# A change to a kernel

A Trainium2 kernel in Tile for eight cores. Each change is traced through the code before it is run; then its result is given, and at the end why.

## The inputs

From the reference program:

~~~python
D_MODEL = 1024
BATCH = 1
SEQ = 1024
DEPTH = 1
DEC_BATCH = 1
DEC_SEQ = 2048
PAST_LEN = 128
D_MIX = 2 * D_MODEL
D_FOURIER = D_MIX // 4
N_FGROUPS = 8
F_GROUP = D_FOURIER // N_FGROUPS
D_SSM = D_MIX - D_FOURIER
HEAD_DIM = 64
N_HEADS = D_SSM // HEAD_DIM
N_BC_GROUPS = 4
HEADS_PER_GROUP = N_HEADS // N_BC_GROUPS
D_STATE = 128
D_CONV = 5
CONV_PAD = D_CONV // 2
CONV_DIM = D_SSM + 2 * N_BC_GROUPS * D_STATE
CHUNK = 128
D_PLE = 256
D_IN_PROJ = 2 * D_FOURIER + D_SSM + CONV_DIM + 2 * N_HEADS
EPS = 1e-6
kernel_name = 'hybrid_fnet_ssd_bidir_encoder'
_drawn_inputs = setup_float32
def setup_float32(seed: int = 0) -> dict:
    key = jax.random.key(0)
    ks = jax.random.split(key, 20)
    nrm = jax.random.normal
    return {
        'x_prompt': nrm(ks[0], (BATCH, SEQ, D_MODEL), jnp.float32),
        'x_sample': nrm(ks[1], (DEC_BATCH, DEC_SEQ, D_MODEL), jnp.float32),
        'p_prompt': nrm(ks[2], (DEPTH, BATCH, SEQ, D_PLE), jnp.float32),
        'p_sample': nrm(ks[3], (DEPTH, DEC_BATCH, DEC_SEQ, D_PLE), jnp.float32),
        'norm_w': 1.0 + 0.02 * nrm(ks[4], (DEPTH, D_MODEL), jnp.float32),
        'w_in': nrm(ks[5], (DEPTH, D_MODEL, D_IN_PROJ), jnp.float32) * D_MODEL ** -0.5,
        'w_fmix': nrm(ks[6], (DEPTH, N_FGROUPS, F_GROUP, F_GROUP), jnp.float32) * F_GROUP ** -0.5,
        'conv_w': nrm(ks[7], (DEPTH, D_CONV, CONV_DIM), jnp.float32) * D_CONV ** -0.5,
        'conv_b': 0.02 * nrm(ks[8], (DEPTH, CONV_DIM), jnp.float32),
        'a_log_f': jnp.log(jax.random.uniform(ks[9], (DEPTH, N_HEADS), jnp.float32, 1.0, 16.0)),
        'a_log_b': jnp.log(jax.random.uniform(ks[10], (DEPTH, N_HEADS), jnp.float32, 1.0, 16.0)),
        'dt_bias_f': _dt_bias(ks[11]),
        'dt_bias_b': _dt_bias(ks[12]),
        'd_skip': 1.0 + 0.1 * nrm(ks[13], (DEPTH, N_HEADS), jnp.float32),
        'ssd_norm_w': 1.0 + 0.02 * nrm(ks[14], (DEPTH, D_SSM), jnp.float32),
        'w_out': nrm(ks[15], (DEPTH, D_MIX, D_MODEL), jnp.float32) * D_MIX ** -0.5,
        'w_ple_in': nrm(ks[16], (DEPTH, D_PLE, D_MODEL), jnp.float32) * D_PLE ** -0.5,
        'w_ple_gate': nrm(ks[17], (DEPTH, D_MODEL, D_MODEL), jnp.float32) * D_MODEL ** -0.5,
        'final_norm_w': 1.0 + 0.02 * nrm(ks[18], (D_MODEL,), jnp.float32),
    }
def setup_float32(seed=0):
    import zlib
    import numpy as np
    out = dict(_drawn_inputs(seed))
    spreads = {}
    factors = {'norm_w': 3.143,
     'conv_b': 9.105,
     'ssd_norm_w': 16.015,
     'final_norm_w': 8.399,
     'd_skip': 8.0}
    for name, (base, spread) in spreads.items():
        noise = np.random.default_rng([zlib.crc32(name.encode()), seed]).standard_normal(out[name].shape)
        drawn = base * np.exp(spread * noise) if base else spread * noise
        out[name] = __import__('jax').numpy.asarray(drawn.astype(out[name].dtype))
    for name, factor in factors.items():
        out[name] = (out[name] * factor).astype(out[name].dtype)
    return out
def setup_inputs():
    return {k: jnp.asarray(v).astype(jnp.bfloat16) for k, v in setup_float32(0).items()}
~~~

## The kernel

This version passes the check below.

~~~python
import numpy as np
import ml_dtypes
import concourse.bass as bass
import concourse.tile as tile
from concourse import mybir
BF = mybir.dt.bfloat16
F32 = mybir.dt.float32
ACTF = mybir.ActivationFunctionType
ALU = mybir.AluOpType
PSUM = bass.MemoryType.PSUM
EPS = 1e-6
ALLC = [list(range(8))]
def input_shard_spec():
    return {}
def _consts(nc):
    bf = ml_dtypes.bfloat16
    j = np.arange(128)[:, None]
    l = np.arange(128)[None, :]
    m = np.stack([(j <= l), (j >= l), (j > l), (j < l), (j == l), np.ones((128, 128))], 1)
    masks = nc.inline_tensor(m.astype(bf), name="c_masks")
    c = np.arange(4)[:, None, None]
    mm = np.arange(512)[None, :, None]
    k = np.arange(512)[None, None, :]
    th = 2 * np.pi * (((c + 4 * mm) * k) % 2048) / 2048.0
    t = np.stack([np.cos(th), np.sin(th)], 1)
    t = t.reshape(4, 2, 4, 128, 512).transpose(3, 0, 2, 1, 4)
    dft = nc.inline_tensor(np.ascontiguousarray(t).astype(bf), name="c_dft")
    tp = np.ascontiguousarray(t[:, :, 0:2, :, 0:512:2])
    dftp = nc.inline_tensor(tp.astype(bf), name="c_dftp")
    a = np.arange(64)
    ph = 2 * np.pi * ((a[:, None] * a[None, :]) % 64) / 64.0
    ch = np.concatenate([np.cos(ph), -np.sin(ph)], 1) / 8.0
    chan = nc.inline_tensor(ch.astype(np.float32).astype(bf), name="c_chan")
    return masks, dft, dftp, chan
def kernel(tc, ins, outs):
    nc = tc.nc
    V, S, G, T = nc.vector, nc.scalar, nc.gpsimd, nc.tensor
    seqs = [("x_prompt", "p_prompt", 1024, 0), ("x_sample", "p_sample", 2048, 1)]
    c_masks, c_dft, c_dftp, c_chan = _consts(nc)
    pid = nc.partition_id()
    grp = pid // 2
    from contextlib import ExitStack
    es = ExitStack()
    with es:
        const = es.enter_context(tc.sbuf_pool(name="const", bufs=1))
        ov = es.enter_context(tc.sbuf_pool(name="ov", bufs=1))
        work = es.enter_context(tc.sbuf_pool(name="work", bufs=2))
        psA = es.enter_context(tc.psum_pool(name="psA", bufs=2))
        psB = es.enter_context(tc.psum_pool(name="psB", bufs=2))
        psC = es.enter_context(tc.psum_pool(name="psC", bufs=2))
        psD = es.enter_context(tc.psum_pool(name="psD", bufs=2))
        KB = 1024
        W = ov.tile([128, 8, 774], BF, name="W", offset=56 * KB)
        win = ins["w_in"]
        xTs = {}
        def load_xT(o, b):
            xT = ov.tile([128, 8, 512], BF, name="xT", bufs=2, offset=69 * KB)
            nc.sync.dma_start_transpose(out=xT[:], in_=o.x[0, b * 512:(b + 1) * 512, :])
            xTs[o.q, b] = xT
        xtoks = {}
        def load_xtok(o, b, eng=None):
            for i in range(4):
                xt = xtoks[o.q, b, i] = const.tile([128, 1024], BF, name="xtok", bufs=4)
                (eng or nc.sync).dma_start(out=xt[:], in_=o.x[0, b * 512 + i * 128:b * 512 + (i + 1) * 128, :])
        def wseg(eng, o, n, src):
            eng.dma_start(out=W[:, :, o:o + n],
                          in_=win[0, :, bass.ds(src, n)].rearrange("(k p) n -> p k n", p=128))
        class Q:
            pass
        qs = []
        for q, (xn, pn, N, si) in enumerate(seqs):
            o = Q()
            o.x, o.p, o.N, o.nch, o.nb, o.q = ins[xn], ins[pn], N, N // 128, N // 512, q
            qs.append(o)
        P, M = qs
        normw = const.tile([128, 8], BF, name="normw")
        normwf = const.tile([128, 8], F32, name="normwf")
        masks = const.tile([128, 6, 128], BF, name="masks")
        U, LO, SUF, PRE, ID, ONE = [masks[:, i, :] for i in range(6)]
        nh = const.tile([128, 4], F32, name="nh")
        def wscale(lo, hi):
            for k in range(8):
                V.tensor_scalar(W[:, k, lo:hi], W[:, k, lo:hi], normwf[:, k:k + 1], None, ALU.mult)
        def load_start():
            load_xT(M, 0)
            nc.scalar.dma_start(out=normw[:], in_=ins["norm_w"][0, :].rearrange("(k p) -> p k", p=128),
                                allow_slow_non_contiguous=True)
            wseg(nc.scalar, 0, 128, 2560 + 192 * pid)
            load_xtok(M, 0, nc.scalar)
            nc.scalar.dma_start(out=masks[:], in_=c_masks[:])
            wseg(nc.sync, 128, 64, 2560 + 128 + 192 * pid)
            wseg(nc.sync, 192, 64, 512 + 64 * pid)
            wseg(nc.sync, 256, 128, 4096 + 128 * grp)
            wseg(nc.sync, 384, 128, 4608 + 128 * grp)
            wseg(nc.sync, 512, 192, 1024 + 192 * pid)
            wseg(nc.sync, 704, 64, 64 * pid)
            wseg(nc.sync, 768, 3, 5120 + 3 * pid)
            wseg(nc.sync, 771, 3, 5144 + 3 * pid)
            V.tensor_copy(normwf[:], normw[:])
            G.memset(nh[:], -0.5)
            setup_loads()
            wscale(0, 128)
            wscale(128, 256)
        dtb = Aneg = dsk = cwT = cbr = diag = Gm = None
        cwr = hv = wf = chan = None
        def setup_loads():
            nonlocal cwr, cbr, hv, wf, chan
            cwr = const.tile([5, 448], BF, name="cwr")
            cw = ins["conv_w"]
            cb = ins["conv_b"]
            csegs = [(0, 192, 192 * pid), (192, 128, 1536 + 128 * grp), (320, 128, 2048 + 128 * grp)]
            cbr = const.tile([1, 448], BF, name="cbr")
            for o, n, src in csegs:
                G.dma_start(out=cwr[:, o:o + n], in_=cw[0, :, bass.ds(src, n)])
                G.dma_start(out=cbr[:, o:o + n], in_=cb[0:1, bass.ds(src, n)])
            hv = const.tile([128, 15], BF, name="hv")
            for i, nm in enumerate(["dt_bias_f", "dt_bias_b", "a_log_f", "a_log_b", "d_skip"]):
                G.dma_start(out=hv[:, 3 * i:3 * i + 3],
                            in_=ins[nm][0:1, bass.ds(3 * pid, 3)].partition_broadcast(128))
            wf = const.tile([64, 64], BF, name="wf")
            G.dma_start(out=wf[:], in_=ins["w_fmix"][0, bass.ds(pid, 1), :, :].rearrange("o c d -> (o c) d"))
            chan = const.tile([64, 128], BF, name="chan")
            G.dma_start(out=chan[:], in_=c_chan[:])
        def setup1():
            nonlocal dtb, Aneg, dsk
            dtb = const.tile([128, 6], F32, name="dtb")
            V.tensor_copy(dtb[:], hv[:, 0:6])
            Aneg = const.tile([128, 6], F32, name="Aneg")
            S.activation(Aneg[:], hv[:, 6:12], ACTF.Exp)
            V.tensor_scalar(Aneg[:], Aneg[:], -1.0, None, ALU.mult)
            dsf = const.tile([128, 3], F32, name="dsf")
            V.tensor_copy(dsf[:], hv[:, 12:15])
            dsk = const.tile([128, 3, 128], BF, name="dsk")
            for h in range(3):
                V.tensor_scalar(dsk[:, h, :], ID, dsf[:, h:h + 1], None, ALU.mult)
        def setup2():
            nonlocal cwT, diag
            cwT = const.tile([128, 4, 6], F32, name="cwT")
            diag = const.tile([128, 4, 5, 128], BF, name="diag")
            for i, (o, n) in enumerate([(0, 128), (128, 64), (192, 128), (320, 128)]):
                pt = psB.tile([128, 2, 8], BF, tag="b", name="pt_cw")
                T.transpose(pt[0:n, 0, 0:5], cwr[:, o:o + n], masks[0:5, 4, 0:5])
                T.transpose(pt[0:n, 1, 0:1], cbr[:, o:o + n], masks[0:1, 4, 0:1])
                V.tensor_copy(cwT[0:n, i, 0:5], pt[0:n, 0, 0:5])
                V.tensor_copy(cwT[0:n, i, 5:6], pt[0:n, 1, 0:1])
                for k in range(5):
                    V.tensor_scalar(diag[0:n, i, k, 0:n], masks[0:n, 4, 0:n], cwT[0:n, i, k:k + 1], None, ALU.mult)
        buildG = None
        def setup3():
            nonlocal Gm, buildG
            pg = psB.tile([128, 128], F32, tag="b", name="pg")
            T.matmul(pg[64:128, 0:64], chan[:, 0:64], wf[:], start=True, stop=True)
            T.matmul(pg[64:128, 64:128], chan[:, 64:128], wf[:], start=True, stop=True)
            pgs = work.tile([128, 128], F32, name="ri")
            S.copy(pgs[64:128, :], pg[64:128, :])
            Gm = const.tile([128, 2, 4, 256], BF, name="Gm")
            lay = [[(0, 1), (0, 1), (1, 1), (1, 1)], [(0, 1), (1, 1), (1, 1), (0, -1)],
                   [(0, 1), (0, -1), (1, 1), (1, -1)], [(0, 1), (1, -1), (1, 1), (0, 1)]]
            def build():
                for q, N in enumerate((1024, 2048)):
                    for c in range(4):
                        for i, (w, sg) in enumerate(lay[c]):
                            G.tensor_scalar(Gm[64:128, q, c, 64 * i:64 * i + 64], pgs[64:128, 64 * w:64 * w + 64],
                                            float(sg) / float(np.sqrt(N)), None, ALU.mult)
                            yield 1
            buildG = build()
        dft = ov.tile([128, 4, 4, 2, 512], BF, name="dft", offset=0)
        dftp = const.tile([128, 4, 2, 2, 256], BF, name="dftp")
        wple = const.tile([128, 2, 1024], BF, name="wple")
        ssw = const.tile([128, 16], BF, name="ssw")
        fnw = const.tile([128, 1024], BF, name="fnw")
        L = {}
        def load_dft():
            for c in range(4):
                nc.sync.dma_start(out=dft[:, c], in_=c_dft[:, c])
            nc.sync.dma_start(out=dftp[:], in_=c_dftp[:])
        def load_small():
            G.memset(ssw[:], 1.0)
            snv = ins["ssd_norm_w"][0, :].rearrange("(r f) -> f r", f=192)
            sswv = ssw[:].rearrange("p (r two) -> p r two", two=2)
            nc.sync.dma_start(out=sswv[:, :, 0], in_=snv[0:128, :], allow_slow_non_contiguous=True)
            nc.sync.dma_start(out=sswv[0:64, :, 1], in_=snv[128:192, :], allow_slow_non_contiguous=True)
            nc.sync.dma_start(out=wple[:], in_=ins["w_ple_in"][0].rearrange("(k p) n -> p k n", p=128))
            nc.sync.dma_start(out=fnw[:], in_=ins["final_norm_w"][:].unsqueeze(0).partition_broadcast(128))
        def load_wout():
            wout = L["wout"] = ov.tile([128, 16, 1024], BF, name="wout", offset=0)
            wo = ins["w_out"]
            for r in range(8):
                b = 512 + 192 * r
                nc.sync.dma_start(out=wout[:, 2 * r, :], in_=wo[0, b:b + 128, :])
                nc.sync.dma_start(out=wout[0:64, 2 * r + 1, :], in_=wo[0, b + 128:b + 192, :])
                nc.sync.dma_start(out=wout[64:128, 2 * r + 1, :], in_=wo[0, 64 * r:64 * r + 64, :])
        def load_wgate():
            wgate = L["wgate"] = ov.tile([128, 8, 1024], BF, name="wgate", offset=32 * KB)
            nc.sync.dma_start(out=wgate[:], in_=ins["w_ple_gate"][0].rearrange("(k p) n -> p k n", p=128))
        for o in qs:
            q, N = o.q, o.N
            off = 32 * KB
            def big(shape, dt, name, nbytes):
                nonlocal off
                if q == 0:
                    return const.tile(shape, dt, name=name)
                t = ov.tile(shape, dt, name=name, offset=off)
                off += nbytes
                return t
            o.C = big([128, N], BF, f"C{q}", 2 * N)
            o.u = big([128, N + 4], BF, f"u{q}", 2 * N + 64)
            o.sz = big([128, o.nch, 256], BF, f"sz{q}", 512 * o.nch)
            o.Sb = big([128, o.nch, 192], BF, f"Sb{q}", 384 * o.nch)
            V.memset(o.u[:, 0:2], 0.0)
            V.memset(o.u[:, N + 2:N + 4], 0.0)
            o.dt = const.tile([128, o.nch, 6], F32, name=f"dt{q}")
            o.a = const.tile([128, o.nch, 6], BF, name=f"a{q}")
            o.ey = const.tile([128, o.nch, 6], F32, name=f"ey{q}")
            o.dec = const.tile([128, o.nch, 6], F32, name=f"dec{q}")
            o.hf = const.tile([128, 192], F32, name=f"hf{q}")
            o.hb = const.tile([128, 192], F32, name=f"hb{q}")
            o.ysend = const.tile([128, o.nch, 258], BF, name=f"ys{q}")
            o.B, o.xs, o.pr, o.rs, o.R = {}, {}, {}, {}, {}
        def sq1(o, b, i):
            if i == 0:
                o.rs[b] = work.tile([128, 4], F32, name="ss", bufs=3)
            xt = xtoks.pop((o.q, b, i))
            S.activation(xt[:], xt[:], ACTF.Square, accum_out=o.rs[b][:, i:i + 1])
        def rfin_a(o, b):
            ss = o.rs[b]
            rstd = work.tile([128, 4], F32, name="rstd", bufs=4)
            V.tensor_scalar(rstd[:], ss[:], 1.0 / 1024, EPS, ALU.mult, ALU.add)
            G.tensor_tensor(rstd[:], rstd[:], nh[:, 0:4], ALU.pow)
            rb = work.tile([128, 4, 128], BF, name="rb", bufs=1)
            for i in range(4):
                V.tensor_scalar(rb[:, i, :], ONE, rstd[:, i:i + 1], None, ALU.mult)
            o.rs[b] = (rstd, rb)
        def rfin_b(o, b):
            rstd, rb = o.rs[b]
            rp = psC.tile([128, 512], F32, tag="c", name="rp")
            for i in range(4):
                T.matmul(rp[:, i * 128:(i + 1) * 128], rb[:, i, :], ID, start=True, stop=True)
            rrow = const.tile([128, 512], F32, name="rrow", bufs=2)
            S.copy(rrow[:], rp[:])
            o.rs[b] = (rstd, rrow)
        def stats(o, b):
            for i in range(4):
                sq1(o, b, i)
            rfin_a(o, b)
            rfin_b(o, b)
        pend = []
        def flush():
            for dst, src in pend:
                S.copy(dst, src)
            pend.clear()
        def in_proj(o, b, early=None):
            xT = xTs[o.q, b]
            pr = o.pr[b] = const.tile([128, 3, 516], BF, name="projr", bufs=3)
            if b == 0:
                V.memset(pr[:, :, 0:2], 0.0)
            else:
                G.tensor_copy(pr[:, :, 0:2], o.pr[b - 1][:, :, 512:514])
            if b == o.nb - 1:
                V.memset(pr[:, :, 514:516], 0.0)
            pps = {}
            def mm(t):
                pp = pps[t] = psA.tile([128, 512], F32, tag="a", name="pp")
                for k in range(8):
                    T.matmul(pp[:], W[:, k, t * 128:(t + 1) * 128], xT[:, k, :], start=(k == 0), stop=(k == 7))
            def evac(t):
                dst = o.u[:, 2 + b * 512:2 + (b + 1) * 512] if t == 1 else pr[:, max(0, t - 1), 2:514]
                V.tensor_tensor(dst, pps[t][:], o.rs[b][1][:], ALU.mult)
            for t in range(4):
                if not (early and t < 2):
                    mm(t)
                elif t == 0:
                    mm(0)
                    mm(1)
                    early()
                evac(t)
                if t == 3 and b > 0:
                    G.tensor_copy(o.pr[b - 1][:, :, 514:516], pr[:, :, 2:4])
                yield 1
            rstd = o.rs[b][0]
            for i in range(4):
                c = b * 4 + i
                pp = psA.tile([128, 262], F32, tag="a", name="ppt")
                for k in range(8):
                    T.matmul(pp[:], xT[:, k, i * 128:(i + 1) * 128], W[:, k, 512:774], start=(k == 0), stop=(k == 7))
                S.activation(o.sz[:, c, :], pp[:, 0:256], ACTF.Silu, scale=rstd[:, i:i + 1])
                flush()
                V.scalar_tensor_tensor(o.dt[:, c, :], pp[:, 256:262], rstd[:, i:i + 1], dtb[:], ALU.mult, ALU.add)
                yield 1
        def softp(o, b):
            cs = slice(b * 4, b * 4 + 4)
            S.activation(o.dt[:, cs, :], o.dt[:, cs, :], ACTF.Softplus)
            V.tensor_tensor(o.a[:, cs, :], o.dt[:, cs, :],
                            Aneg[:].unsqueeze(1).to_broadcast([128, 4, 6]), ALU.mult)
        def conv(o, b):
            pr = o.pr[b]
            for t in range(2):
                pc = psB.tile([128, 512], F32, tag="b", name="pc")
                for k in range(5):
                    T.matmul(pc[:], diag[:, 2 + t, k, :], pr[:, 1 + t, k:k + 512],
                             start=(k == 0), stop=(k == 4))
                if t == 0:
                    o.B[b] = work.tile([128, 512], BF, name="Bc")
                    dst = o.B[b][:]
                else:
                    dst = o.C[:, b * 512:(b + 1) * 512]
                S.activation(dst, pc[:], ACTF.Silu, bias=cwT[:, 2 + t, 5:6])
                yield 1
            o.xs[b] = work.tile([128, 4, 192], BF, name="xs")
            for i in range(4):
                c = b * 4 + i
                pc = psB.tile([128, 192], F32, tag="b", name="pcx")
                T.matmul(pc[:], masks[0:1, 5, :], cbr[:, 0:192], start=True, stop=False, skip_group_check=True)
                for k in range(5):
                    T.matmul(pc[:, 0:128], pr[:, 0, i * 128 + k:i * 128 + k + 128], diag[:, 0, k, :],
                             start=False, stop=(k == 4), skip_group_check=True)
                for k in range(5):
                    T.matmul(pc[:, 128:192], o.u[0:64, c * 128 + k:c * 128 + k + 128], diag[0:64, 1, k, 0:64],
                             start=False, stop=(k == 4), skip_group_check=True)
                S.activation(o.xs[b][:, i, :], pc[:], ACTF.Silu)
                yield 1
        def mkR(o, c):
            R = o.R[c] = work.tile([128, 2, 3, 128], BF, name="R", bufs=3)
            for d, m in enumerate((U, LO)):
                G.tensor_tensor(R[:, d], m.unsqueeze(1).to_broadcast([128, 3, 128]),
                                o.a[:, c, 3 * d:3 * d + 3].unsqueeze(2).to_broadcast([128, 3, 128]), ALU.mult)
        def intra(o, b, nxt=None, fill=None, ahead=False):
            cs = slice(b * 4, b * 4 + 4)
            pd = psC.tile([128, 3, 4, 6], F32, tag="c", name="pd")
            for d, (m_in, m_ex) in enumerate([(U, SUF), (LO, PRE)]):
                hs = slice(3 * d, 3 * d + 3)
                T.matmul(pd[:, 0, :, hs], m_in, o.a[:, cs, hs], start=True, stop=True, skip_group_check=True)
                T.matmul(pd[:, 1, :, hs], m_ex, o.a[:, cs, hs], start=True, stop=True, skip_group_check=True)
            T.matmul(pd[:, 2], ONE, o.a[:, cs, :], start=True, stop=True, skip_group_check=True)
            S.activation(o.ey[:, cs, :], pd[:, 0], ACTF.Exp)
            S.activation(o.dec[:, cs, :], pd[:, 2], ACTF.Exp)
            wgt = work.tile([128, 4, 2, 6], BF, name="wgt")
            S.activation(wgt[:, :, 1, :], pd[:, 1], ACTF.Exp)
            V.tensor_tensor(wgt[:, :, 1, :], wgt[:, :, 1, :], o.dt[:, cs, :], ALU.mult)
            V.tensor_copy(wgt[:, :, 0, :], o.dt[:, cs, :])
            pb = psB.tile([128, 4, 128], BF, tag="b", name="pb")
            for i in range(4):
                c = b * 4 + i
                T.transpose(pb[:, i, :], o.B[b][:, i * 128:(i + 1) * 128], ID)
            Bt = work.tile([128, 4, 128], BF, name="Bt")
            S.copy(Bt[:], pb[:])
            pcb = psA.tile([128, 4, 128], F32, tag="a", name="pcb")
            for i in range(4):
                c = b * 4 + i
                T.matmul(pcb[:, i, :], o.B[b][:, i * 128:(i + 1) * 128], o.C[:, c * 128:(c + 1) * 128],
                         start=True, stop=True)
            cbm = work.tile([128, 4, 2, 128], BF, name="cbm")
            V.tensor_tensor(cbm[:], pcb[:].unsqueeze(2).to_broadcast([128, 4, 2, 128]),
                            masks[:, 0:2, :].unsqueeze(1).to_broadcast([128, 4, 2, 128]), ALU.mult)
            Es = {}
            def expo(i):
                c = b * 4 + i
                R = o.R.pop(c)
                pse = psC.tile([128, 3, 128], F32, tag="c", name="pse")
                T.matmul(pse[:], SUF, R[:, 0], start=True, stop=False)
                T.matmul(pse[:], PRE, R[:, 1], start=False, stop=True)
                E = Es[i] = work.tile([128, 3, 128], BF, name="E", bufs=3)
                S.activation(E[:], pse[:], ACTF.Exp)
            def chunk_a(i):
                c = b * 4 + i
                E = Es[i]
                GG = work.tile([128, 2, 3, 128], BF, name="GG")
                V.tensor_tensor(GG[:], E[:].unsqueeze(1).to_broadcast([128, 2, 3, 128]),
                                cbm[:, i].unsqueeze(2).to_broadcast([128, 2, 3, 128]), ALU.mult)
                XX = work.tile([128, 2, 6, 64], BF, name="XX")
                xsv = o.xs[b][:, i, :].rearrange("p (h d) -> p h d", h=3)
                for v, eng in ((1, G), (0, V)):
                    eng.tensor_tensor(XX[:, v].rearrange("p (d h) e -> p d h e", d=2),
                                      xsv.unsqueeze(1).to_broadcast([128, 2, 3, 64]),
                                      wgt[:, i, v].rearrange("p (d h) -> p d h", d=2).unsqueeze(3).to_broadcast([128, 2, 3, 64]),
                                      ALU.mult)
                return GG, XX
            def chunk_b(i, GG, XX):
                c = b * 4 + i
                pS = psD.tile([128, 384], F32, tag="d", name="pS")
                T.matmul(pS[:], Bt[:, i, :], XX[:, 1].rearrange("p h d -> p (h d)"), start=True, stop=True)
                pend.append((o.Sb[:, c, :], pS[:, 192:384]))
                if c > 0:
                    po = psC.tile([128, 3, 64], F32, tag="c", name="pof")
                    T.matmul(po[:].rearrange("p h d -> p (h d)"), o.C[:, c * 128:(c + 1) * 128], o.Hf[:], start=True, stop=True)
                py = psD.tile([128, 192], F32, tag="d", name="py")
                for h in range(3):
                    T.matmul(py[:, 64 * h:64 * h + 64], dsk[:, h, :], o.xs[b][:, i, 64 * h:64 * h + 64],
                             start=True, stop=False, skip_group_check=True)
                    for d in range(2):
                        T.matmul(py[:, 64 * h:64 * h + 64], GG[:, d, h, :], XX[:, 0, 3 * d + h, :],
                                 start=False, stop=(d == 1), skip_group_check=True)
                yd = o.ysend[:, c, 0:192]
                if c == 0:
                    V.memset(o.hf[:], 0.0)
                    S.copy(yd, py[:])
                else:
                    t = work.tile([128, 3, 64], BF, name="tf")
                    V.tensor_tensor(t[:], po[:], o.ey[:, c, 0:3].unsqueeze(2).to_broadcast([128, 3, 64]), ALU.mult)
                    V.tensor_tensor(yd, py[:], t[:].rearrange("p h d -> p (h d)"), ALU.add)
                if c < o.nch - 1:
                    for h in range(3):
                        hs = slice(64 * h, 64 * h + 64)
                        V.scalar_tensor_tensor(o.hf[:, hs], o.hf[:, hs], o.dec[:, c, h:h + 1], pS[:, hs],
                                               ALU.mult, ALU.add)
                    o.Hf = work.tile([128, 192], BF, name="Hf")
                    V.tensor_copy(o.Hf[:], o.hf[:])
            expo(0)
            for i in range(4):
                t3 = chunk_a(i)
                if i < 2:
                    mkR(o, b * 4 + i + 2)
                if ahead and i < 3:
                    expo(i + 1)
                    flush()
                if fill:
                    fill(i)
                if not ahead and i < 3:
                    expo(i + 1)
                flush()
                if nxt and i == 3:
                    rfin_a(*nxt)
                chunk_b(i, *t3)
                if nxt and i < 2:
                    sq1(*nxt, 2 * i)
                    sq1(*nxt, 2 * i + 1)
        def fourierZ(o):
            nkt = o.N // 512
            Z = o.Z = const.tile([128, 4, nkt, 256], BF, name="Z", tag="Z")
            for c in range(4):
                for kh in range(nkt // 2):
                    pz = psA.tile([128, 2, 256], F32, tag="a", name="pz")
                    for kt in range(2):
                        s0 = 2 + c + 512 * (2 * kh + kt)
                        T.matmul(pz[:, kt], o.u[64:128, s0:s0 + 509:4], Gm[64:128, o.q, c, :], start=True, stop=True)
                    if (c + kh) % 2:
                        S.copy(Z[:, c, 2 * kh:2 * kh + 2, :], pz[:])
                    else:
                        V.tensor_copy(Z[:, c, 2 * kh:2 * kh + 2, :], pz[:])
                    yield 1
        def fourierK(o):
            nkt = o.N // 512
            Z = o.Z
            tab = dft if nkt == 4 else dftp
            for j in range(nkt):
                pf = psB.tile([128, 256], F32, tag="b", name="pf")
                for half in range(2):
                    lst = [(c, kt, s) for c in ((0, 2), (1, 3))[half] for kt in range(nkt) for s in range(2)]
                    for n, (c, kt, s) in enumerate(lst):
                        k0 = 128 * j
                        T.matmul(pf[:, 128 * half:128 * half + 128],
                                 tab[:, c, kt, s, k0:k0 + 128],
                                 Z[:, c, kt, 128 * s:128 * s + 128],
                                 start=(n == 0), stop=(n == len(lst) - 1), skip_group_check=True)
                ri = work.tile([128, 128], F32, name="ri")
                S.copy(ri[:], pf[:, 128:256])
                yy = work.tile([128, 4, 64], F32, name="yy", bufs=1)
                V.tensor_tensor(yy[:, 0:2].rearrange("p a b -> p (a b)"), pf[:, 0:128], ri[:], ALU.add)
                V.tensor_tensor(yy[:, 2:4].rearrange("p a b -> p (a b)"), pf[:, 0:128], ri[:], ALU.subtract)
                V.tensor_tensor(o.ysend[:, j::nkt, 192:256], yy[:], o.sz[:, j::nkt, 192:256], ALU.mult)
                yield 1
        def hstep(o, c):
            if c <= 0:
                return
            if c == o.nch - 1:
                V.tensor_copy(o.hb[:], o.Sb[:, c, :])
            else:
                for h in range(3):
                    hs = slice(64 * h, 64 * h + 64)
                    V.scalar_tensor_tensor(o.hb[:, hs], o.hb[:, hs], o.dec[:, c, 3 + h:4 + h], o.Sb[:, c, hs],
                                           ALU.mult, ALU.add)
            o.Hb[c - 1] = work.tile([128, 192], BF, name="Hb", bufs=4)
            G.tensor_copy(o.Hb[c - 1][:], o.hb[:])
        def run(g, n=1000):
            for _ in range(n):
                if next(g, None) is None:
                    break
        def outputs(o, hi, lo):
            if hi == o.nch:
                o.Hb = {}
                hstep(o, hi - 1)
                hstep(o, hi - 2)
            for c in range(hi - 1, lo - 1, -1):
                ys = o.ysend[:, c, 0:192]
                hstep(o, c - 2)
                if c < o.nch - 1:
                    po = psD.tile([128, 3, 64], F32, tag="d", name="po")
                    T.matmul(po[:].rearrange("p h d -> p (h d)"), o.C[:, c * 128:(c + 1) * 128],
                             o.Hb.pop(c)[:], start=True, stop=True)
                    t = work.tile([128, 3, 64], BF, name="tb")
                    V.tensor_tensor(t[:], po[:], o.ey[:, c, 3:6].unsqueeze(2).to_broadcast([128, 3, 64]), ALU.mult)
                    V.tensor_tensor(ys, ys, t[:].rearrange("p h d -> p (h d)"), ALU.add)
                G.tensor_tensor(ys, ys, o.sz[:, c, 0:192], ALU.mult)
                yield 1
        def sumsq(o, hi, lo):
            for c in range(hi - 1, lo - 1, -1):
                sqs = work.tile([128, 192], BF, name="sqs")
                S.activation(sqs[:], o.ysend[:, c, 0:192], ACTF.Square,
                             accum_out=o.ysend[:, c, 256:258].bitcast(F32))
                yield 1
        def a2a(o, half, rnd):
            if rnd == 1:
                Y = work.tile([128, 8, 258], BF, name="Y", bufs=1)
            else:
                Y = ov.tile([128, 8, 258], BF, name="YA", offset=64 * KB)
            with tc.collective(replica_groups=ALLC, shared_outs=[Y[:]], sems=1) as cc:
                (recv,) = cc.sems
                inc = cc.remote_dma_broadcast_einops(Y[:].bitcast(mybir.dt.int32), o.ysend[:, 8 * half:8 * half + 8, :].bitcast(mybir.dt.int32), remote_sem=recv,
                                                     rearrange="R p S f -> S p R f")
                cc.wait_inc(recv, 16, acquire=[Y[:]])
            return Y
        def bload(o, half):
            xr = const.tile([128, 1024], BF, name="xtok", bufs=4)
            row = (8 * half + pid) * 128
            nc.sync.dma_start(out=xr[:], in_=o.x[0, bass.ds(row, 128), :])
            pr = work.tile([128, 256], BF, name="pr", bufs=2)
            nc.sync.dma_start(out=pr[:], in_=o.p[0, 0, bass.ds(row, 128), :])
            return xr, pr
        def body(late, o, half, Y, ld, tail=False):
            wout, wgate = L["wout"], L["wgate"]
            xr, pr = ld
            pT = late.tile([128, 2, 128], BF, name="pT", bufs=1)
            def trp():
                pt = psB.tile([128, 2, 128], BF, tag="b", name="ptP")
                for i in range(2):
                    T.transpose(pt[:, i, :], pr[:, 128 * i:128 * i + 128], ID)
                S.copy(pT[:], pt[:])
            if tail:
                trp()
            sv = Y[:, :, 256:258].bitcast(F32).rearrange("p (g t) o -> p g (t o)", t=2)
            gs = late.tile([128, 4], F32, name="gs")
            V.tensor_tensor(gs[:], sv[:, :, 0], sv[:, :, 1], ALU.add)
            V.tensor_scalar(gs[:], gs[:], 1.0 / 384, EPS, ALU.mult, ALU.add)
            G.tensor_tensor(gs[:], gs[:], nh[:, 0:4], ALU.pow)
            for r in range(8):
                V.tensor_scalar(Y[:, r, 0:192], Y[:, r, 0:192], gs[:, r // 2:r // 2 + 1], None, ALU.mult)
            yield 1
            YT = ov.tile([128, 16, 128], BF, name="YT", offset=69 * KB)
            h = ov.tile([128, 1024], F32, name="h", offset=73 * KB)
            hb = ov.tile([128, 1024], BF, name="hbf", tag="hbf", offset=79 * KB)
            phs = []
            def tr(q4):
                pt = psB.tile([128, 4, 128], BF, tag="b", name="ptY")
                for i in range(4):
                    kk = q4 * 4 + i
                    T.transpose(pt[:, i, :], Y[:, kk // 2, 128 * (kk % 2):128 * (kk % 2) + 128], ID)
                V.tensor_tensor(YT[:, q4 * 4:q4 * 4 + 4, :], pt[:],
                                ssw[:, q4 * 4:q4 * 4 + 4].unsqueeze(2).to_broadcast([128, 4, 128]), ALU.mult)
            def mm(n, k0, k1):
                if k0 == 0:
                    phs.append(psA.tile([128, 512], F32, tag="a", name="ph"))
                for k in range(k0, k1):
                    T.matmul(phs[n][:], YT[:, k, :], wout[:, k, 512 * n:512 * n + 512], start=(k == 0), stop=(k == 15))
            def res(n):
                ns = slice(512 * n, 512 * n + 512)
                V.tensor_tensor(h[:, ns], phs[n][:], xr[:, ns], ALU.add)
                S.copy(hb[:, ns], h[:, ns])
            def gate(n, k0, k1, ns):
                if k0 == 0:
                    pgs2.append(psA.tile([128, 512], F32, tag="a", name="pg2"))
                for k in range(k0, k1):
                    T.matmul(pgs2[n][:, 0:ns.stop - ns.start], hT[:, k, :], wgate[:, k, ns],
                             start=(k == 0), stop=(k == 7))
            def ple(n):
                pl = psC.tile([128, 512], F32, tag="c", name="pl")
                for k in range(2):
                    T.matmul(pl[:], pT[:, k, :], wple[:, k, 512 * n:512 * n + 512], start=(k == 0), stop=(k == 1))
                return pl
            def tanh(n, ns):
                w = ns.stop - ns.start
                gt = ov.tile([128, 512], F32, name="gt", offset=81 * KB)
                S.activation(gt[:, 0:w], pgs2[n][:, 0:w], ACTF.Tanh, scale=0.5)
                return gt
            def mixin(n, ns, pl, gt):
                w = ns.stop - ns.start
                V.scalar_tensor_tensor(gt[:, 0:w], gt[:, 0:w], 1.0, pl, ALU.add, ALU.mult)
                V.scalar_tensor_tensor(h[:, ns], gt[:, 0:w], 0.5, h[:, ns], ALU.mult, ALU.add)
                S.activation(gt[:, 0:w], h[:, ns], ACTF.Square, accum_out=s2[:, n:n + 1])
            pgs2, pls = [], []
            if tail:
                tr(0)
                for q4 in range(4):
                    if q4 < 3:
                        tr(q4 + 1)
                    mm(0, 4 * q4, 4 * q4 + 4)
                    if q4 == 0:
                        pls.append(ple(0))
                    if q4 < 3:
                        mm(1, 4 * q4, 4 * q4 + 4)
                        yield 1
                res(0)
                mm(1, 12, 16)
                res(1)
                pls.append(ple(1))
                yield 1
            else:
                for q4 in range(4):
                    tr(q4)
                    if q4 % 2:
                        yield 1
                trp()
                for n in range(2):
                    for q4 in range(4):
                        mm(n, 4 * q4, 4 * q4 + 4)
                        if q4 == 3:
                            res(n)
                        yield 1
            hT = ov.tile([128, 8, 128], BF, name="hT", offset=77 * KB)
            for q4 in range(2):
                pt = psB.tile([128, 4, 128], BF, tag="b", name="ptH")
                for i in range(4):
                    kk = q4 * 4 + i
                    T.transpose(pt[:, i, :], hb[:, 128 * kk:128 * kk + 128], ID)
                S.copy(hT[:, q4 * 4:q4 * 4 + 4, :], pt[:])
            yield 1
            cuts = [(0, 512), (512, 768), (768, 1024)] if tail else [(0, 512), (512, 1024)]
            s2 = late.tile([128, 3], F32, name="s2")
            for n, (lo, hi) in enumerate(cuts):
                gate(n, 0, 4, slice(lo, hi))
                yield 1
                gate(n, 4, 8, slice(lo, hi))
                pl = pls[lo // 512] if tail else ple(n)
                gt = tanh(n, slice(lo, hi))
                yield 1
                mixin(n, slice(lo, hi), pl[:, lo % 512:lo % 512 + hi - lo], gt)
                yield 1
            rs = late.tile([128, 1], F32, name="rs")
            V.tensor_tensor(rs[:], s2[:, 0:1], s2[:, 1:2], ALU.add)
            if tail:
                V.tensor_tensor(rs[:], rs[:], s2[:, 2:3], ALU.add)
            V.tensor_scalar(rs[:], rs[:], 1.0 / 1024, EPS, ALU.mult, ALU.add)
            G.tensor_tensor(rs[:], rs[:], nh[:, 0:1], ALU.pow)
            if tail:
                last(o, half, h, rs)
                return
            om = const.tile([128, 1024], BF, name="xtok", bufs=4)
            S.mul(om[:], h[:], rs[:, 0:1])
            yield 1
            V.tensor_tensor(om[:], om[:], fnw[:], ALU.mult)
            bcast(o, half, om)
        def last(o, half, h, rs):
            og_t = ov.tile([128, 2, 8, 512], BF, name="og", offset=48 * KB)
            with tc.collective(replica_groups=ALLC, shared_outs=[og_t[:]], sems=2) as cc:
                for n in range(2):
                    ns = slice(512 * n, 512 * n + 512)
                    om = const.tile([128, 1024], BF, name="xtok", bufs=4)
                    V.scalar_tensor_tensor(om[:, 0:512], h[:, ns], rs[:, 0:1], fnw[:, ns], ALU.mult, ALU.mult)
                    cc.remote_dma_broadcast_einops(og_t[:, n], om[:, 0:512], remote_sem=cc.sems[n],
                                                   repeat="R p f -> S p R f")
                for n in range(2):
                    cc.wait_inc(cc.sems[n], 16, acquire=[og_t[:, n]])
            ovw = outs[o.q][0, 1024 * half:1024 * half + 1024, :].rearrange("(r p) f -> p r f", p=128)
            for n in range(2):
                nc.sync.dma_start(out=ovw[:, :, 512 * n:512 * n + 512], in_=og_t[:, n])
        def bcast(o, half, om):
            og_t = ov.tile([128, 8, 1024], BF, name="og", offset=48 * KB)
            with tc.collective(replica_groups=ALLC, shared_outs=[og_t[:]], sems=1) as cc:
                (recv,) = cc.sems
                cc.remote_dma_broadcast_einops(og_t[:], om[:], remote_sem=recv, repeat="R p f -> S p R f")
                cc.wait_inc(recv, 16, acquire=[og_t[:]])
            ovw = outs[o.q][0, 1024 * half:1024 * half + 1024, :].rearrange("(r p) f -> p r f", p=128)
            nc.sync.dma_start(out=ovw, in_=og_t[:])
        def mix(*gens):
            tot = max(n for _, n in gens)
            done = [0] * len(gens)
            for k in range(1, tot + 1):
                for x, (g, n) in enumerate(gens):
                    want = (k * n + tot - 1) // tot
                    run(g, want - done[x])
                    done[x] = want
            for g, n in gens:
                run(g)
        late = work
        with tc.manual_schedule(engines={mybir.EngineType.Activation, mybir.EngineType.SP, mybir.EngineType.PE,
                                         mybir.EngineType.Pool}):
            def soft(o, b):
                softp(o, b)
                mkR(o, 4 * b)
                mkR(o, 4 * b + 1)
            with tc.manual_schedule(engines={mybir.EngineType.DVE}):
                load_start()
                def early():
                    stats(M, 0)
                    wscale(256, 384)
                ip = in_proj(M, 0, early)
                run(ip, 1)
                load_xtok(M, 1)
                load_xT(M, 1)
                run(ip, 1)
                wscale(384, 512)
                run(ip, 2)
                wscale(512, 774)
                for i in range(4):
                    sq1(M, 1, i)
                setup1()
                rfin_a(M, 1)
                run(ip)
                rfin_b(M, 1)
                load_xtok(M, 2)
                load_xT(M, 2)
                setup2()
                for i in range(4):
                    sq1(M, 2, i)
                ip = in_proj(M, 1)
                run(ip, 4)
                rfin_a(M, 2)
                load_xtok(M, 3)
                run(ip)
                rfin_b(M, 2)
                setup3()
                load_dft()
                softp(M, 0)
                softp(M, 1)
                mkR(M, 0)
                mkR(M, 1)
                run(buildG, 8)
                load_xT(M, 3)
                run(conv(M, 0))
                ip = in_proj(M, 2)
                intra(M, 0, (M, 3), lambda i: run(ip, i < 3))
                run(buildG, 8)
                mkR(M, 4)
                mkR(M, 5)
                run(ip, 1)
                load_xtok(P, 0)
                load_small()
                run(ip)
                load_xT(P, 0)
                rfin_b(M, 3)
                run(conv(M, 1))
                ip = in_proj(M, 3)
                intra(M, 1, (P, 0), lambda i: run(ip, i < 3))
                run(buildG)
                soft(M, 2)
                run(ip, 1)
                load_xtok(P, 1)
                run(ip)
                load_xT(P, 1)
                rfin_b(P, 0)
                run(conv(M, 2))
                ip = in_proj(P, 0)
                intra(M, 2, (P, 1), lambda i: run(ip, i < 3))
                soft(M, 3)
                run(ip, 1)
                run(ip)
                rfin_b(P, 1)
                mix((conv(M, 3), 6), (fourierZ(M), 8))
                ip = in_proj(P, 1)
                intra(M, 3, None, lambda i: run(ip, i < 3))
                run(ip, 1)
            flush()
            fk = fourierK(M)
            oM, sM = outputs(M, 16, 0), sumsq(M, 16, 0)
            c0, c1 = conv(P, 0), conv(P, 1)
            fills = [(ip, 1)] * 4 + [(fk, 1)] * 4 + [(c0, 1)] * 6 + [(c1, 1)] * 6
            Y0 = None
            for k, (g, n) in enumerate(fills):
                run(oM, 1)
                run(g, n)
                if k == 3:
                    run(ip)
                    softp(P, 0)
                    softp(P, 1)
                    mkR(P, 0)
                    mkR(P, 1)
                if k == 7:
                    run(fk)
                    load_wout()
                if k >= 4:
                    run(sM, 1)
                if k == 12:
                    Y0 = a2a(M, 1, 0)
                    ld0 = bload(M, 1)
                if k == 15:
                    load_wgate()
            run(c0)
            run(c1)
            run(oM)
            g0 = body(late, M, 1, Y0, ld0)
            run(g0, 1)
            st = {}
            def fill0(i):
                if i == 0:
                    run(sM)
                    st["Y1"] = a2a(M, 0, 1)
                    st["ld1"] = bload(M, 0)
                if i < 3:
                    run(g0, (1, 5, 4)[i])
                else:
                    run(fourierZ(P))
                    st["g1"] = body(late, M, 0, st["Y1"], st["ld1"])
                    run(st["g1"], 2)
            intra(P, 0, None, fill0, True)
            mkR(P, 4)
            mkR(P, 5)
            g1 = st["g1"]
            sched = [[(g0, 1), (g1, 1)], [(g0, 3)], [(g0, 9)], [(g1, 4)]]
            def fill1(i):
                for g, n in sched[i]:
                    run(g, n)
            intra(P, 1, None, fill1, True)
            flush()
            fk = fourierK(P)
            ob, sP = outputs(P, 8, 0), sumsq(P, 8, 0)
            pieces = [fk, g1, g1, fk, g1, g1, g1, g1]
            for k in range(8):
                run(ob, 1)
                run(pieces[k], 1)
                if k >= 1:
                    run(sP, 1)
            run(ob)
            run(fk)
            run(sP)
            Y2 = a2a(P, 0, 2)
            ld2 = bload(P, 0)
            run(g1, 1)
            with tc.manual_schedule(engines={mybir.EngineType.DVE}):
                g2 = body(late, P, 0, Y2, ld2, True)
                run(g1, 3)
                run(g2, 2)
                run(g1, 2)
                run(g2, 1)
                run(g1)
                run(g2)
~~~

## The check

Each version is built for the chip and then run in the instruction-level simulator with its race detector on. The run must end, and the outputs must be finite and agree with the reference within bounds. A version can fail by a data race, a semaphore race, a deadlock, NaN or inf, wrong values, a read of memory that it has not written, or a refusal by the build. The simulator fills memory that was never written with NaN and refuses most reads of bytes that still belong to an earlier tile. Tile gives a tile its slot at its first write; tiles of one tag take their slots in the order in which the code first writes them, while other ready work may be reordered; a deadlock over slots is found when the kernel is built.

## Change 1, to the kernel above

~~~diff
--- before.py
+++ after.py
@@ -413,6 +413,8 @@
                 if ahead and i < 3:
                     expo(i + 1)
                     flush()
+                if ahead and i == 3:
+                    flush()
                 if fill:
                     fill(i)
                 if not ahead and i < 3:
@@ -531,7 +533,10 @@
             gs = late.tile([128, 4], F32, name="gs")
             V.tensor_tensor(gs[:], sv[:, :, 0], sv[:, :, 1], ALU.add)
             V.tensor_scalar(gs[:], gs[:], 1.0 / 384, EPS, ALU.mult, ALU.add)
-            G.tensor_tensor(gs[:], gs[:], nh[:, 0:4], ALU.pow)
+            if tail:
+                V.tensor_scalar(gs[:], gs[:], -0.5, None, ALU.pow)
+            else:
+                G.tensor_tensor(gs[:], gs[:], nh[:, 0:4], ALU.pow)
             for r in range(8):
                 V.tensor_scalar(Y[:, r, 0:192], Y[:, r, 0:192], gs[:, r // 2:r // 2 + 1], None, ALU.mult)
             yield 1
@@ -568,7 +573,10 @@
                 return pl
             def tanh(n, ns):
                 w = ns.stop - ns.start
-                gt = ov.tile([128, 512], F32, name="gt", offset=81 * KB)
+                if n == 0 or not tail:
+                    gt = ov.tile([128, 512], F32, name="gt", offset=81 * KB)
+                else:
+                    gt = ov.tile([128, 256], F32, name=f"gt{n}", offset=(82 + n) * KB)
                 S.activation(gt[:, 0:w], pgs2[n][:, 0:w], ACTF.Tanh, scale=0.5)
                 return gt
             def mixin(n, ns, pl, gt):
@@ -623,13 +631,19 @@
                 gt = tanh(n, slice(lo, hi))
                 yield 1
                 mixin(n, slice(lo, hi), pl[:, lo % 512:lo % 512 + hi - lo], gt)
+                if tail and n == 1:
+                    rs0 = late.tile([128, 1], F32, name="rs0")
+                    V.tensor_tensor(rs0[:], s2[:, 0:1], s2[:, 1:2], ALU.add)
+                    V.tensor_scalar(rs0[:], rs0[:], 1.0 / 1024, EPS, ALU.mult, ALU.add)
                 yield 1
             rs = late.tile([128, 1], F32, name="rs")
-            V.tensor_tensor(rs[:], s2[:, 0:1], s2[:, 1:2], ALU.add)
             if tail:
-                V.tensor_tensor(rs[:], rs[:], s2[:, 2:3], ALU.add)
-            V.tensor_scalar(rs[:], rs[:], 1.0 / 1024, EPS, ALU.mult, ALU.add)
-            G.tensor_tensor(rs[:], rs[:], nh[:, 0:1], ALU.pow)
+                V.scalar_tensor_tensor(rs[:], s2[:, 2:3], 1.0 / 1024, rs0[:], ALU.mult, ALU.add)
+                V.tensor_scalar(rs[:], rs[:], -0.5, None, ALU.pow)
+            else:
+                V.tensor_tensor(rs[:], s2[:, 0:1], s2[:, 1:2], ALU.add)
+                V.tensor_scalar(rs[:], rs[:], 1.0 / 1024, EPS, ALU.mult, ALU.add)
+                G.tensor_tensor(rs[:], rs[:], nh[:, 0:1], ALU.pow)
             if tail:
                 last(o, half, h, rs)
                 return
@@ -794,7 +808,7 @@
             mkR(P, 4)
             mkR(P, 5)
             g1 = st["g1"]
-            sched = [[(g0, 1), (g1, 1)], [(g0, 3)], [(g0, 9)], [(g1, 4)]]
+            sched = [[(g0, 1), (g1, 1)], [(g0, 3)], [(g0, 4)], [(g0, 9), (g1, 4)]]
             def fill1(i):
                 for g, n in sched[i]:
                     run(g, n)
@@ -802,7 +816,7 @@
             flush()
             fk = fourierK(P)
             ob, sP = outputs(P, 8, 0), sumsq(P, 8, 0)
-            pieces = [fk, g1, g1, fk, g1, g1, g1, g1]
+            pieces = [fk, g1, g1, fk, g1, g1, ob, ob]
             for k in range(8):
                 run(ob, 1)
                 run(pieces[k], 1)
@@ -813,7 +827,7 @@
             run(sP)
             Y2 = a2a(P, 0, 2)
             ld2 = bload(P, 0)
-            run(g1, 1)
+            run(g1, 2)
             with tc.manual_schedule(engines={mybir.EngineType.DVE}):
                 g2 = body(late, P, 0, Y2, ld2, True)
                 run(g1, 3)
~~~

### Trace

**Step 1. The hunks.**
- `intra`: with `ahead`, an extra `flush()` at i == 3 before `fill(3)`. It moves the pending Scalar copies from `pS[:, 192:384]` (tag "d") into `o.Sb`.
- `body`, `gs`: in the tail, the power moves from Pool to Vector, in place, with immediate -0.5.
- `tanh`: tail pieces n = 1 and 2 get own tiles `gt1`, `gt2` at 83 KB and 84 KB, [128, 256] F32.
- End of `body`: `rs0` (work pool) is formed after `mixin(1)` in the tail, then `rs` is formed from `s2[:, 2:3]` and `rs0`, with the power on Vector.
- `sched` for `fill1`: g0 gets 4 steps at i = 2 and the rest at i = 3, ahead of g1's 4.
- `pieces`: the last two g1 steps become `ob`.
- `run(g1, 1)` before the last block becomes `run(g1, 2)`.

**Step 2. The extra flush.** Is `pend` complete at i == 3? `chunk_b(2)` appended one pair at i = 2, and this flush copies it earlier than the existing flush, which then finds an empty list. `chunk_b(3)` appends the last pair, and the `flush()` after `intra` copies it. Each pair is copied once, so this closes.

**Step 3. The powers on Vector.** `gs` and `rs` are F32 SBUF tiles. The input is a mean of squares plus EPS, so it is positive. One SBUF tensor and an immediate go in, and SBUF comes out. The Trainium skill does not give an accuracy for `pow` on Vector. Nothing printed makes the operands illegal.

**Step 4. The new gt tiles.** `gt` takes 512 × 4 = 2048 bytes, 81 to 83 KB. `gt1` takes 1024 bytes, 83 to 84 KB, and `gt2` 84 to 85 KB. `xT` already spans 69 KB + 2 × 8 KB = 85 KB, so the pool does not grow. Tail cuts 1 and 2 are 256 wide, so w = 256 fits. `S.activation(gt[:, 0:w], ...)` writes before `mixin` reads. This closes.

**Step 5. rs0 arithmetic.** `rs0` = (s2[0] + s2[1])/1024 + EPS. `rs` = s2[2]/1024 + rs0. That is the old value. `s2` columns 0 and 1 are written by `mixin(0)` and `mixin(1)`, before the new lines, and column 2 by `mixin(2)`, before `rs`. The values agree.

**Step 6. Counting a non-tail body.** Yields, in order:
- 1 after scaling Y.
- 2 and 3 after `tr(1)` and `tr(3)`.
- Step 4 opens with `trp()`. The matmuls give yields 4 to 7 for n = 0 and 8 to 11 for n = 1.
- 12 after `hT`.
- 13: `gate(0, 0, 4)`. 14: `gate(0, 4, 8)`, `ple(0)`, `tanh`. 15: `mixin(0)`.
- 16: `gate(1, 0, 4)`. 17: `gate(1, 4, 8)`, `ple(1)`, `tanh`. 18: `mixin(1)`.
- 19: `S.mul(om...)`. The 20th call runs `bcast` and ends.

**Step 7. g0 against g1 in fill1.** Does g1 overtake a tile that g0 still reads? g0 has 1 + (1 + 5 + 4) = 11 steps before `fill1`. Then 12, 15 and 19, and at i = 3 `(g0, 9)` finishes it before g1 moves. g1 stands at 3 there and goes to 7, so its `trp()` (step 4, `pT` with bufs=1) and `res(0)` (step 7, tile `h`) are issued after every g0 reader. This order holds.

**Step 8. ob in pieces.** `ob` has 8 steps. Trips k = 0..5 take six, k = 6 takes two, and k = 7 finds it exhausted. `sP` at k handles chunk 8 - k, which `ob` finished by trip k - 1. The two `fk` steps at k = 0 and 3 cover both j. No fault here.

**Step 9. g1 against g2.** g1: 7 after `fill1`. `pieces` holds four g1 entries, giving 11. `run(g1, 2)` gives 13. Inside the last block `run(g1, 3)` gives 16. The old count was 7 + 6 + 1 + 3 = 17. So when `run(g2, 2)` comes, g1's step 17 has not been issued: `gate(1, 4, 8)`, `ple(1)` and `tanh(1)` follow g2's first two steps in code order.

**Step 10. What g2's first two steps need.** Is a slot of g1 still held? g2 has tail=True, so step 1 runs `trp()`, with `S.copy(pT[:], pt[:])` into `late.tile([128, 2, 128], BF, name="pT", bufs=1)`. The only slot belongs to g1's `pT`, whose last readers are the two matmuls of g1's `ple(1)`. So the Scalar copy waits for those Tensor matmuls.

g2's step 2 issues `tr(0)`, `tr(1)`, `mm(0, 0, 4)`, then `pls.append(ple(0))`, which reads g2's `pT` and hence waits for that copy. `manual_schedule` names PE and Activation, and the innermost block adds DVE, so Tensor work keeps code order. g1's `ple(1)` is issued by `run(g1, 2)` after `run(g2, 2)`, behind g2's `ple(0)` on PE. The cycle is: g2's copy into `pT` waits on g1's `ple(1)`, which stands behind g2's `ple(0)`, which waits on the copy.

**Step 11. A second cycle by PSUM.** Tag "a" in `psA` has bufs=2. First writes in order: g1's `pgs2[0]` (step 13), `pgs2[1]` (step 16), then g2's `phs[0]` and `phs[1]`. `phs[0]` takes the slot of `pgs2[0]`, whose tanh ran in step 14. `phs[1]`, in `mm(1, 0, 4)` of g2's step 2, needs the slot of `pgs2[1]`, still half accumulated: `gate(1, 4, 8)` and its tanh are in step 17, the gate matmuls behind it on PE. That is an independent cycle of the same kind. With 17 steps, as before the change, both tiles had their last readers issued before g2 began.

**Step 12. The remaining places.** `h` of g2 is written at `res(0)` in g2's step 5, after `run(g1)` ends g1, so that tile is not in dispute. `xtok` order is ld0, ld1, om0, ld2, then om1 and the tail's two, and the early holders are read out by then.

**Step 13. Weighing.** The value changes, new tiles and `fill1` order hold up. The fault is the step count: g1 enters the last block one step short, so g2 asks for the sole `pT` slot, and for a third "a" bank, before their last g1 readers are issued on the ordered PE and Activation queues. This does not depend on timing and leaves no legal order. The forecast is a deadlock over slots, found at build time.

Verdict before the run: it deadlocks (chance of passing: 3 in 100).

### Result

The version deadlocked.

~~~text
concourse.bass_interp.DeadlockException: Deadlock detected!
Tile pT_3319 (needed by I-3323, InstTensorCopy from kernel.py::529) is waiting for a slot of tag 'pT' (without tag= or offset=, a tile's tag is its name) of pool 'work' (bufs=1); all of that tag's slots are held by pT_2803.
If the tiles on a line above must be live at the same time, raise bufs= for their tag or give some of them another tag.
Core 0, ins I-3357, InstMatmult from kernel.py::572 deadlocked waiting for instruction I-3323, InstTensorCopy from kernel.py::529 to complete in instruction I-3357
Core 0, ins I-3358, InstMatmult from kernel.py::572 deadlocked waiting for instruction I-3323, InstTensorCopy from kernel.py::529 to complete in instruction I-3358
Core 0, ins I-3358, InstMatmult from kernel.py::572 deadlocked waiting for instruction I-3357, InstMatmult from kernel.py::572 to start in instruction I-3358
Core 0, ins I-3360, InstMatmult from kernel.py::558 deadlocked waiting for instruction I-3358, InstMatmult from kernel.py::572 to start in instruction I-3360
Core 0, ins I-3361, InstMatmult from kernel.py::558 deadlocked waiting for instruction I-3360, InstMatmult from kernel.py::558 to start in instruction I-3361
Core 0, ins I-3362, InstMatmult from kernel.py::558 deadlocked waiting for instruction I-3361, InstMatmult from kernel.py::558 to start in instruction I-3362
Core 0, ins I-3364, InstMatmult from kernel.py::567 deadlocked waiting for instruction I-3363, InstMatmult from kernel.py::558 to start in instruction I-3364
Core 0, ins I-3365, InstMatmult from kernel.py::567 deadlocked waiting for instruction I-3364, InstMatmult from kernel.py::567 to start in instruction I-3365
Core 0, ins I-3366, InstMatmult from kernel.py::567 deadlocked waiting for instruction I-3365, InstMatmult from /opt
~~~

## Trying a fix

Steps 9 to 11 found this: `pT_3319`, wanted by copy I-3323 (line 529), meets `pT_2803` of `g1`; `ple` matmul I-3357 waits for I-3323, and `gate` matmul I-3364 stands behind both. The repair must issue step 17 of `g1` first; adding it outside the block restores the entry count 14.

~~~diff
--- before.py
+++ after.py
@@ -828,5 +828,5 @@
             Y2 = a2a(P, 0, 2)
             ld2 = bload(P, 0)
-            run(g1, 2)
+            run(g1, 3)
             with tc.manual_schedule(engines={mybir.EngineType.DVE}):
                 g2 = body(late, P, 0, Y2, ld2, True)
~~~

`g1` now counts 7, 11, 14 and then 17 before `run(g2, 2)`, so `ple(1)` and both tanh reads precede the requests for `pT` and the two "a" banks. The later `run(g1, 2)` reaches 19 as before the change. No tile or space is added. What remains is the part that the deadlock hid: the powers on Vector and the new `gt` tiles, whose ranges and arithmetic hold on paper. Chance of passing: 92 in 100.

The patched version stopped with an error in the simulator.

~~~text
concourse.bass_interp.WorkerFailure: Worker process crashed during simulation: 1 (exit code 1), 3 (exit code 1), 4 (exit code 1), 5 (exit code 1), 6 (exit code 1), 7 (exit code 1), 8 (exit code 1)
Worker 1 raised NotImplementedError: DVE TensorScalarPtr wait:S[DVE_88]>=540 out=[dt.float32@gs_3333_set:[[4, 128], [1, 4]]] in=[dt.float32@gs_3333_set:[[4, 128], [1, 4]], -0.5] op0=AluOpType.pow reverse0=False op1=AluOpType.bypass reverse1=False apply_transpose=False is_tensor_scalar_addr=False is_scalar_tensor_tensor=False is_tensor_tensor_scan=False negate_second_output=False  update:S[DVE_88]++1 layer=timed_kernel: pow has no VectorE implementation on trn2 (neuron-cc rejects it); use GpSimd
(The other workers' errors are in this exception's `raised`, and on stderr.)
~~~

### A second try, on top of the first

The slot deadlock is gone: the run reached the simulator, and a fault that it hid now shows. Worker 1 refuses the Vector instruction on `gs_3333` with scalar -0.5 and op0 pow, because pow has no VectorE implementation on trn2. That is the tail's `V.tensor_scalar(gs[:], gs[:], -0.5, None, ALU.pow)`, which change 1 put in place of the Pool power. Step 3 of the trace wrongly found nothing illegal there. The same slip stands at the end of `body`, in `V.tensor_scalar(rs[:], rs[:], -0.5, None, ALU.pow)`, and would be refused next. A repair can run both powers on Pool. There `nh`, set to -0.5, already supplies the exponent for `gs`, `rs` and `rstd`. The early `rs0` sum and the other parts of the change can stay.

~~~diff
--- before.py
+++ after.py
@@ -534,8 +534,5 @@
             V.tensor_tensor(gs[:], sv[:, :, 0], sv[:, :, 1], ALU.add)
             V.tensor_scalar(gs[:], gs[:], 1.0 / 384, EPS, ALU.mult, ALU.add)
-            if tail:
-                V.tensor_scalar(gs[:], gs[:], -0.5, None, ALU.pow)
-            else:
-                G.tensor_tensor(gs[:], gs[:], nh[:, 0:4], ALU.pow)
+            G.tensor_tensor(gs[:], gs[:], nh[:, 0:4], ALU.pow)
             for r in range(8):
                 V.tensor_scalar(Y[:, r, 0:192], Y[:, r, 0:192], gs[:, r // 2:r // 2 + 1], None, ALU.mult)
@@ -640,5 +637,5 @@
             if tail:
                 V.scalar_tensor_tensor(rs[:], s2[:, 2:3], 1.0 / 1024, rs0[:], ALU.mult, ALU.add)
-                V.tensor_scalar(rs[:], rs[:], -0.5, None, ALU.pow)
+                G.tensor_tensor(rs[:], rs[:], nh[:, 0:1], ALU.pow)
             else:
                 V.tensor_tensor(rs[:], s2[:, 0:1], s2[:, 1:2], ALU.add)
~~~

Both powers take the form that the passing kernel used, on F32 SBUF tiles with `nh` of equal shape, and no Vector pow is left. Pool gets the tail's two powers back at their old places in its order: the first ahead of the last two broadcasts, the second just before `last`. `rs0` keeps the sum exact up to rounding. The remaining risk is a value or race fault in the later `g0` broadcast or the new `gt` tiles, which no run has yet cleared. Chance of passing: 93 in 100.

The patched version passed the check.

The pass confirms that the added `g1` step and both powers on Pool clear the check; the patched version was not run on a chip. The hunks cure both faults, and no run tested the two power hunks apart. Only the tail's powers on Vector are given up.

## Why change 1 failed

Two rules decide the case. A tag with bufs=1 has one slot, as the first message says, and the manual schedule in the code keeps PE in code order, so g1's last readers of `pT` must be issued before g2's dependents. Before the change the count 7 + 6 + 1 + 3 = 17 protected the same `pT` and `trp()` lines.

The second fault is independent of slots: by the second message, `pow` has no Vector implementation on trn2 and belongs on GpSimd. Before the change each power in `body` and in `rfin_a` was a `G.tensor_tensor` with `nh` as the exponent, which kept this kernel within that rule.

On a chip. The build stops while the instructions are being ordered, so no program exists and nothing reaches a chip.

The trace in hindsight. Steps 9 and 10 decided the deadlock: the recount 7, 11, 13, 16 and the cycle through `pT` hold.

One sentence of step 2 is false for one of the two calls: no `flush()` directly follows `intra(P, 0)`, and its last pair is copied by the first `flush()` inside `intra(P, 1)`. Each pair is still copied once, so the step's conclusion stands.

Step 3 missed a fault. It asked whether the operands were legal, but the operation itself has no Vector implementation, as the first try's run showed. Step 13's weighing, which put the whole fault in the step count, falls short for the same reason.

Step 11's second cycle, over the two "a" banks, holds by the code, though the printed part of the first message names no such wait. The patched version does not have it, because g1 reaches 17 first.

The patched version keeps the gt tiles, `rs0`, the extra flush, the new `sched` and the new `pieces`, so the check accepts those together.

To carry over. When steps of an interleaved generator are moved between lists, recount how far it has advanced at each point where another generator first writes a tile of a tag it still holds. When all slots of a tag are held, each last reader of the tile whose slot is wanted that runs on an engine kept in code order must stand before that engine's first instruction that makes, or depends on, the next tile's first write. With bufs=1 that already holds for the second tile of the tag. When an operation is moved to another engine, check that the engine implements it, and not only that the operands are legal.
